# A change to a kernel

A Trainium2 kernel in raw Bass. Each change is traced through the code before it is run; then its result is given, and at the end why.

## The inputs

From the reference program:

~~~python
D_MODEL = 1024
BATCH = 1
SEQ = 256
DEPTH = 1
D_MIX = D_MODEL
ATTN_WIDTH = D_MIX // 2
N_DIFF_HEADS = 4
DIFF_HEAD_DIM = ATTN_WIDTH // (2 * N_DIFF_HEADS)
DIFF_V_DIM = 2 * DIFF_HEAD_DIM
ATTN_QK = N_DIFF_HEADS * 2 * DIFF_HEAD_DIM
POOL_WIDTH = D_MIX - ATTN_WIDTH
POOL_WINDOWS = (2, 4, 8, 16)
N_POOL_GROUPS = len(POOL_WINDOWS)
POOL_GROUP_DIM = POOL_WIDTH // N_POOL_GROUPS
D_IN_PROJ = 2 * ATTN_QK + ATTN_WIDTH + POOL_WIDTH
ROPE_THETA = 500000.0
ROPE_DIM = DIFF_HEAD_DIM // 4
Q_BLOCK = 128
N_EXPERTS = 32
TOP_K = 4
D_EXPERT = D_MODEL
SWIGLU_LIMIT = 7.0
SWIGLU_ALPHA = 1.702
MOE_BLOCK = 128
PLE_DIM = 256
EPS = 1e-6
N_Q_HEADS = 8
N_KV_HEADS = 2
GROUP = N_Q_HEADS // N_KV_HEADS
HEAD_DIM = 64
ROT_DIM = HEAD_DIM // 4
WINDOW = 128
ATTN_BLOCK = 128
ATTN_WIDTH_2 = N_Q_HEADS * HEAD_DIM
KV_WIDTH = N_KV_HEADS * HEAD_DIM
HGRN_HEADS = 4
HGRN_KEY_DIM = 128
HGRN_VAL_DIM = 128
HGRN_KEY_WIDTH = HGRN_HEADS * HGRN_KEY_DIM
HGRN_WIDTH = HGRN_HEADS * HGRN_VAL_DIM
def setup_inputs(seed=0):
    out = dict(first_inputs(seed))
    for name, value in second_inputs(seed + 1).items():
        if name != "x":
            out[name + "_2"] = value
    return out
def setup_inputs(seed=0):
    import zlib
    import numpy as np
    out = dict(_drawn_inputs(seed))
    spreads = {}
    factors = {'lam_k2': 5.372,
     'b_gate': 3.732,
     'b_up': 8.0,
     'b_down': 6.212,
     'ple_gate_norm': 6.747,
     'ple_post_norm': 5.24,
     'norm1_w_2': 4.134,
     'q_norm_w_2': 8.0,
     'k_norm_w_2': 7.299,
     'attn_sinks_2': 200.0,
     'hgrn_lower_bounds_2': 2.836,
     'hgrn_norm_w_2': 20.326,
     'b_router_group_2': 64.0,
     'b_router_expert_2': 64.0,
     'norm2_w_2': 8.0,
     'w_router_group_2': 3.638,
     'w_router_expert_2': 3.527,
     'w_gate_experts_2': 3.305,
     'w_up_experts_2': 3.115,
     'w_down_experts_2': 3.111}
    for name, (base, spread) in spreads.items():
        noise = np.random.default_rng([zlib.crc32(name.encode()), seed]).standard_normal(out[name].shape)
        drawn = base * np.exp(spread * noise) if base else spread * noise
        out[name] = __import__('jax').numpy.asarray(drawn.astype(out[name].dtype))
    for name, factor in factors.items():
        out[name] = (out[name] * factor).astype(out[name].dtype)
    return out
~~~

## The kernel

This version passes the check below. Parts that the changes do not touch are left out, as marked.

~~~python
import math
from contextlib import ExitStack
import numpy as np
import concourse.bass as bass
from concourse import mybir
from concourse.bass import ds
F32 = mybir.dt.float32
I32 = mybir.dt.int32
ALU = mybir.AluOpType
ACT = mybir.ActivationFunctionType
X = mybir.AxisListType.X
P = 128
T = 256
TT = T // P
D = 1024
DC = D // P
# ... lines 17 to 24 stand in the diff
ROPE_THETA = 500000.0
ROT = 16
SUB = 16
NSUB = T // SUB
LAMBDA_INIT = 0.8 - 0.6 * math.exp(-0.3 * 0)
A_NORM, F_NORM, G_NORM, N1_NORM, N2_NORM = range(5)
NORM_NTH = (1, 4, 5, 7, 10)
QK_NTH, SUB_NTH, EMB_NTH, QK2_NTH, HG_NTH = 2, 3, 6, 8, 9
def two_blocks(nc, w, out):
    ctx = ExitStack()
    sems = {}
    def sem(name):
        if name not in sems:
            sems[name] = ctx.enter_context(nc.semaphore(name))
        return sems[name]
    def sb(name, shape, dt=F32):
        return ctx.enter_context(nc.sbuf_tensor(name, shape, dt))
    with ctx:
        ring = sb("ring", [P, SLOTS, SLOT])
        h = sb("h", [P, TT, D])
        xs = sb("xs", [P, TT, D])
        xT = sb("xT", [P, DC, T])
        Z = sb("Z", [P, TT, 4864])
        scr = sb("scr", [P, 9216])
        ps = ctx.enter_context(nc.psum_tensor("ps", [P, 8, 512], F32))
        ident = sb("ident", [P, P])
        zeros = sb("zeros", [P, P])
        ones = sb("ones", [P, P])
        mask_own = sb("mask_own", [P, 2 * P])
        mask_win = sb("mask_win", [P, 2 * P])
        tri = sb("tri", [P, P])
        blk = sb("blk", [P, P])
        spread = sb("spread", [P, P + SUB - 1])
        iota = sb("iota", [P, CAP])
# ... lines 59 to 65 stand in the diff
        posf = sb("posf", [P, 2 * TT])
        ang = sb("ang", [P, 4, 8])
        red = sb("red", [P, 2, 4, 8])
        trig = sb("trig", [P, 2, 4, 8])
        qkw = sb("qkw", [P, 2, 64])
        qkw2 = sb("qkw2", [P, 2, 64])
        lams = sb("lams", [P, 4, 64])
        subln = sb("subln", [P, P])
        brt = sb("brt", [P, E])
        brt2 = sb("brt2", [P, 36])
        sinks = sb("sinks", [P, 8])
        lbc = sb("lbc", [P, 2, 4])
        lb = sb("lb", [P, 3, 4])
        hnorm = sb("hnorm", [P, P])
        st = sb("st", [P, 160])
        lst = sb("lst", [1, 48], I32)
        def bank(k):
            return ps[:, k, :]
# ... lines 84 to 86 left out
        qkT = scr[:, 0:2048].rearrange("p (g t) -> p g t", t=T)
        sc1 = scr[:, 2048:4096].rearrange("p (g k) -> p g k", k=T)
        sc0 = scr[:, 4096:5120].rearrange("p (g k) -> p g k", k=P)
        tmp = scr[:, 5120:6144]
        wT = scr[:, 6144:7680].rearrange("p (g q) -> p g q", q=P)
        poolT = scr[:, 7680:8704].rearrange("p (g t) -> p g t", t=T)
        poolM = Z[:, 0, 2048:4096].rearrange("p (s g t) -> p s g t", s=2, g=4)
        wpool = Z[:, 1, 2048:2560].rearrange("p (g d) -> p g d", g=4)
        pscale = Z[:, 1, 2560:3072]
        post = Z[:, 1, 3840:4864]
        bias_gu = Z[:, 0, 0:512]
        bias_dn = Z[0:E, 0, 2048:3072]
        act_g, act_t, act_h = (Z[:, 0, 3072 + 512 * k:3584 + 512 * k] for k in range(3))
        moe = Z[:, 1, :]
# ... lines 101 to 118 stand in the diff
        front = [cols("w_in", 512 * k, 512) for k in range(4)] + [cols("w_out", 512 * k, 512) for k in range(2)]
        def slot(s, c, n):
            return ring[:, s, 0:c * n].rearrange("p (c n) -> p c n", c=c)
        W2 = "w_in_2"
        middle = [(cols("w_ple_proj", 0, 1024), 4), (cols("w_ple_gate", 0, 512), 6), (cols("w_ple_gate", 512, 512), 8),
                  (cols(W2, 0, 512), 10), (cols(W2, 512, 256), 12), (cols(W2, 768, 512), 14),
# ... lines 125 to 132 left out
        HC = (4, 2)
        GATES = ("w_gate", "w_gate_experts_2")
        UPS = ("w_up", "w_up_experts_2")
        DOWNS = ("w_down", "w_down_experts_2")
# ... lines 137 to 139 left out
        def expert_loads(k, e, s0):
            def src(name, text, **sizes):
                return w[name][0, ds(e, 1)].rearrange(text, p=P, **sizes)
            if k == 0:
                loads = []
                for i, name in enumerate((GATES[0], UPS[0])):
                    for q in range(2):
                        v = src(name, "a (p c) n -> p (a c n)")
                        loads.append((s0 + 2 * i + q, ring[:, s0 + 2 * i + q, :], v[:, SLOT * q:SLOT * (q + 1)]))
                v = src(DOWNS[0], "a (j p c) n -> p j (a c n)", j=2)
                for j in range(2):
                    loads.append((s0 + 4 + j, ring[:, s0 + 4 + j, :], v[:, j, :]))
                return loads
            loads = []
            for q in range(2):
# ... lines 155 to 162 stand in the diff
        PAIR = (1, 2)
        NEXT = (["one_hot", "one_hot", "bias", "picked"], ["one_hot", "one_hot", "picked"])
        OWN = (["gated", "gated", "gate_min", "clip", "prod", "hidden", "hid"], ["gated", "gated", "prod", "hidden"])
        AHEAD = ("one_hot", "picked", "rows", "gathered", "turned")
        STEPS = {"act": ["rows", "sigmoid", "back", "hid", "y"], "pe": ["gathered", "turned", "back", "hid", "scattered"]}
        def count(k, q, who, step, p):
            if q[0] == "m":
                before = 0 if k == 0 else E + 1 if step in AHEAD else E
                return (2 if step in ("one_hot", "gated") else 1) * (p + 1 + before)
# ... lines 172 to 174 left out
        def done_by(q, who, step):
            return sem(f"m_{who}_{step}" if q[0] == "m" else q + who)
        def after(eng, k, q, who, step, p):
            eng.wait_ge(done_by(q, who, step), count(k, q, who, step, p))
# ... lines 179 to 205 left out
        def _(sp):
            for a in range(TT):
                sp.dma_start(h[:, a, :], w["x"][0, a * P:(a + 1) * P, :]).then_inc(sem("x_loaded"), 16)
            for k, name in enumerate(("attn_norm", "ffn_norm", "ple_gate_norm", "norm1_w_2", "norm2_w_2")):
                sp.dma_start(gcol[:, k, :], w[name][0].rearrange("(p c) -> p c", p=P)).then_inc(sem("gains_loaded"), 16)
            for s, (src, c, n) in enumerate(front):
                sp.dma_start(slot(s, c, n), src).then_inc(full[s], 16)
            def experts(k, first):
                for u in range(PAIR[k]):
                    for s, dst, src in expert_loads(k, u, PER[k] * u):
                        first(s)
                        sp.dma_start(dst, src).then_inc(full[s], 16)
                with sp.Fori(1, E // PAIR[k]) as n:
                    for u in range(PAIR[k]):
                        for s, dst, src in expert_loads(k, n * PAIR[k] + u, PER[k] * u):
                            sp.wait_ge(free[s], n + FREE0[k][s])
                            sp.dma_start(dst, src).then_inc(full[s], 16)
                sp.wait_ge(sem("list"), k + 1)
                n = sp.value_load(lst[0:1, 0:1], min_val=0, max_val=NLIST)
                with sp.If(n > 0):
                    with sp.Fori(0, n) as i:
                        e = sp.value_load(lst[0:1, ds(i + 1, 1)], min_val=0, max_val=E - 1)
                        seen = [0] * SLOTS
                        for s, dst, src in expert_loads(k, e, 0):
# ... lines 230 to 233 left out
                            sp.dma_start(dst, src).then_inc(sem(f"over_full{k}_{s}"), 16)
# ... lines 235 to 237 left out
            for i, ((src, c, n), _) in enumerate(middle):
# ... lines 239 to 243 left out
                sp.dma_start(slot(s, c, n), src).then_inc(full[s], 16)
            last_use = [max(x[1] for x in middle[s::SLOTS]) for s in range(SLOTS)]
            experts(1, lambda s: sp.wait_ge(sem("dense2"), last_use[s]))
            for a in range(TT):
                sp.wait_ge(sem("moe_out"), TT + a + 1)
# ... lines 249 to 251 left out
        def _(pool):
            done = [0]
            def step(ins):
                ins.then_inc(sem("pool_chain"), 1)
                done[0] += 1
                pool.wait_ge(sem("pool_chain"), done[0])
# ... lines 258 to 261 left out
            pool.affine_select(out=ident[:, :], in_=ident[:, :], compare_op=ALU.not_equal, fill=1.0, base=0,
                               pattern=[[-1, P]], channel_multiplier=1).then_inc(sem("ident"), 1)
            for k in range(ROT // 2):
                pool.memset(freq[:, k:k + 1], float(np.float32(ROPE_THETA) ** np.float32(-2 * k / ROT)))
# ... lines 266 to 273 left out
            select(mask_win[:, 0:P], ALU.is_gt, NEG, 0, [[1, P]], -1)
            select(tri[:, :], ALU.is_gt, 0.0, 0, [[1, P]], -1)
            select(blk[:, :], ALU.is_ge, 0.0, 0, [[-SUB, P // SUB], [0, SUB]], 1)
            select(blk[:, :], ALU.is_ge, 0.0, SUB - 1, [[SUB, P // SUB], [0, SUB]], -1)
            step(pool.iota(iota[:, :], pattern=[[1, CAP]], base=0, channel_multiplier=0,
# ... lines 279 to 286 stand in the diff
                for t in range(win - 1):
                    last = pool.memset(poolM[:, 0, g, t:t + 1], 1.0 / (t + 1))
                step(last)
                select(band, ALU.is_ge, 0.0, 0, [[-P, 2], [1, T]], -1)
                select(band, ALU.is_ge, 0.0, win - 1, [[P, 2], [-1, T]], 1)
            for s in range(2):
                v = poolM[:, s, :, s * P:(s + 1) * P]
                step(pool.tensor_tensor(v, v, ident[:, None, :].broadcast_to([P, 4, P]), ALU.subtract))
            pool.wait_ge(sem("ident"), 1)
            step(pool.tensor_tensor(sel[:, 0:E], ident[:, 0:E], ident[:, E:2 * E], ALU.add))
            for r in (2, 3):
                step(pool.tensor_tensor(sel[:, 0:E], sel[:, 0:E], ident[:, r * E:(r + 1) * E], ALU.add))
# ... lines 299 to 304 left out
            for dst, src in ((wrt[:, :, 0:E], w["w_router"][0].rearrange("(p c) e -> p c e", p=P)),
# ... lines 306 to 310 left out
                pool.dma_start(dst, src).then_inc(sem("router_loaded"), 16)
# ... lines 312 to 317 left out
            for dst, src in ((wrt[:, :, 0:4], w["w_router_group_2"][0].rearrange("(p c) e -> p c e", p=P)),
                             (wrt[:, :, 4:36], w["w_router_expert_2"][0].rearrange("(p c) e -> p c e", p=P))):
                pool.dma_start(dst, src).then_inc(sem("router_loaded"), 16)
        @block.scalar
        def _(act):
            def load(dst, src, name="small_loaded"):
                act.dma_start(dst, src, allow_slow_non_contiguous=src.shape[-1] * src.ap[-1][0] != src.shape[-1]).then_inc(sem(name), 16)
# ... lines 325 to 356 left out
            for j in range(8):
                act.wait_ge(sem("proj"), j + 1)
                act.copy(Z[:, j % 2, (j // 2) * 512:(j // 2 + 1) * 512], bank((4 + j) % 8)).then_inc(sem("z_copied"), 1)
# ... lines 360 to 363 left out
            for g in range(2):
                act.copy(poolT[:, 2 * g:2 * g + 2, :], bank(4 + g).rearrange("p (g t) -> p g t", g=2)).then_inc(sem("pool_copied"), 1)
# ... lines 366 to 380 left out
            act.copy(wT[:, 4:8, :], bank(5).rearrange("p (g q) -> p g q", g=4)).then_inc(sem("w_copied_act"), 1)
# ... lines 382 to 387 left out
            def experts(k, ready):
                norm((F_NORM, N2_NORM)[k], ready)
                if k == 1:
                    act.wait_ge(sem("group_max"), 1)
                    for a in range(TT):
                        act.activation(few[:, 100 + 4 * a:104 + 4 * a], logit[:, a, 0:4], ACT.Exp, bias=few[:, 8 + a:9 + a],
                                       accum_out=few[:, 12 + a:13 + a]).then_inc(sem("group_exp"), 1)
                act.wait_ge(sem("top"), k + 1)
                for a in range(TT):
                    act.activation(gat[:, a, :], logit[:, a, NR[k] - E:NR[k]], ACT.Exp, bias=few[:, a:a + 1])\
                        .then_inc(sem("gate_exp"), 1)
                if k == 0:
                    act.wait_ge(sem("gates_turned"), 1)
                    act.copy(gates_T, bank(7)[0:E, 0:T]).then_inc(sem("gates_copied"), 1)
                def sigmoid(q, p, n, s0):
                    if k == 0:
                        after(act, k, q, "dve", "gate_min", p)
# ... lines 405 to 424 stand in the diff
                    with act.Fori(0, E) as p:
                        sigmoid(q, p, p, 0)
                        leave_back(q, p)
                        leave_rows(q, p + 1)
                        leave_hid(q, p)
                        leave_y(q, p, p, 0)
                else:
                    def overlapped(p, n, s0, prev=None):
                        sigmoid(q, p, n, s0)
# ... lines 434 to 455 left out
            norm(G_NORM, lambda a: act.wait_ge(sem("moe_out"), a + 1))
            act.wait_ge(sem("p_turned"), 1)
            act.copy(pT, bank(4).rearrange("p (c t) -> p c t", c=2)).then_inc(sem("p_copied"), 1)
# ... lines 459 to 464 left out
            for b in range(4):
                n, a = b // 2, b % 2
                act.wait_ge(sem("dense2"), 5 + b)
                act.activation(xs[:, a, 512 * n:512 * (n + 1)], bank(4 + b), ACT.Sigmoid).then_inc(sem("ple_gate"), 1)
            norm(N1_NORM, lambda a: act.wait_ge(sem("embedded"), a + 1))
            def leave(i):
                act.wait_ge(sem("dense2"), 9 + i)
                b, a = bank(i % 4), i % 2
                if i < 2:
                    ins = act.copy(Z[:, a, 0:512].rearrange("p (i j d) -> p j i d", i=4, j=2),
                                   b.rearrange("p (j i d) -> p j i d", j=2, i=4))
                elif i < 4:
                    ins = act.copy(Z[:, a, 512:768], b[:, 0:256])
                elif i < 6:
                    ins = act.copy(hq[:, 512 * a:512 * (a + 1)], b)
                elif i < 8:
                    ins = act.activation(fg[:, 512 * a:512 * (a + 1)], b, ACT.Sigmoid)
                elif i < 12:
                    lo = 768 + 512 * ((i - 8) // 2)
                    ins = act.copy(Z[:, a, lo:lo + 512], b)
                else:
                    lo = 1792 + 512 * ((i - 12) // 2)
                    ins = act.activation(Z[:, a, lo:lo + 512], b, ACT.Sigmoid)
                ins.then_inc(sem("d2_copied"), 1)
# ... lines 489 to 495 left out
            act.activation(lb[:, 0, :], lb[:, 2, :], ACT.Sigmoid).then_inc(sem("lb_sig"), 1)
            act.wait_ge(sem("d2_copied"), 6)
            act.activation(xs[:, 0, :], hq, ACT.Sigmoid).then_inc(sem("q_sig"), 1)
# ... lines 499 to 501 left out
            for a in range(TT):
                act.activation(xs[:, 1, 512 * a:512 * (a + 1)], Z[:, a, 1280:1792], ACT.Sigmoid).then_inc(sem("g_sig"), 1)
# ... lines 504 to 517 left out
            act.copy(w_b[:, 0:512], bank(0)).then_inc(sem("oT_act"), 1)
# ... lines 519 to 526 left out
        def _(dve):
            done = [0]
            def step(ins):
                ins.then_inc(sem("dve_chain"), 1)
                done[0] += 1
                dve.wait_ge(sem("dve_chain"), done[0])
            tt, ts, stt = dve.tensor_tensor, dve.tensor_scalar, dve.scalar_tensor_tensor
            def norm(k):
                dve.wait_ge(sem("norm_sumsq"), 2 * (k + 1))
                ts(ms, ss, 1.0 / D, EPS, ALU.mult, ALU.add).then_inc(sem("mean_sq"), 1)
                dve.wait_ge(sem("root"), NORM_NTH[k])
                step(dve.reciprocal(rstd, rt))
                for a in range(TT):
                    ts(xs[:, a, :], h[:, a, :], rstd[:, a:a + 1], None, ALU.mult).then_inc(sem("norm_xs"), 1)
# ... lines 541 to 546 left out
            def head_rms(src, ngroup, width, junk, nth):
                step(tt(junk, src, src, ALU.mult))
                step(dve.tensor_reduce(qss[:, 0:ngroup], junk, X, ALU.add))
                ts(qms[:, 0:ngroup], qss[:, 0:ngroup], 1.0 / width, EPS, ALU.mult, ALU.add).then_inc(sem("mean_sq"), 1)
# ... lines 551 to 585 left out
            ts(red[:, :, :, :], red[:, :, :, :], pi, -pi, ALU.min, ALU.max).then_inc(sem("angles"), 1)
# ... lines 587 to 589 left out
            dve.tensor_reduce(lam[:, 0:2], lams[:, 0:4:2, :], X, ALU.add).then_inc(sem("lam_sums"), 1)
# ... lines 591 to 596 left out
            ts(qms, qss, 1.0 / 64, EPS, ALU.mult, ALU.add).then_inc(sem("mean_sq"), 1)
# ... lines 598 to 610 left out
            for a in range(TT):
                dve.wait_ge(sem("pool_y"), a + 1)
                tt(xs[:, a, 512:1024], bank(2 + a), pscale, ALU.mult).then_inc(sem("mix_ready"), 1)
# ... lines 614 to 620 left out
            ts(qss[:, 0:8], qrs[:, 0:8], -1.0, None, ALU.mult).then_inc(sem("row_max"), 1)
# ... lines 622 to 629 left out
            ts(qss[:, 8:16], qrs[:, 8:16], -1.0, None, ALU.mult).then_inc(sem("row_max"), 1)
# ... lines 631 to 648 left out
            for a in range(TT):
                tt(xs[:, a, 0:512].rearrange("p (g d) -> p g d", d=P), o[:, 4 * a:4 * a + 4, :],
                   subln[:, None, :].broadcast_to([P, 4, P]), ALU.mult).then_inc(sem("mix_ready"), 1)
# ... lines 652 to 660 left out
            def experts(k):
# ... lines 662 to 668 left out
                if k == 1:
# ... lines 670 to 681 left out
                    ts(few[:, 8:10], few[:, 4:6], -1.0, None, ALU.mult).then_inc(sem("group_max"), 1)
# ... lines 683 to 692 left out
                ts(few[:, 0:TT], top[:, :, 0], -1.0, None, ALU.mult).then_inc(sem("top"), 1)
# ... lines 694 to 696 left out
                step(dve.tensor_reduce(few[:, 2:4], gat[:, :, :], X, ALU.add))
                if k == 1:
                    dve.wait_ge(sem("group_exp"), TT)
                    step(tt(few[:, 2:4], few[:, 2:4], few[:, 12:14], ALU.mult))
                step(dve.reciprocal(few[:, 6:8], few[:, 2:4]))
                tt(gat[:, :, :], gat[:, :, :], few[:, 6:8, None].broadcast_to([P, TT, E]), ALU.mult)\
                    .then_inc(sem("gates"), 1)
                dve.wait_ge(sem("ranks"), k + 1)
# ... lines 705 to 727 stand in the diff
                        stage(dve, k, q, n, s0, "gate")
                        ts(act_g, bank(4), 7.0, None, ALU.min).then_inc(done_by(q, "dve", "gate_min"), 1)
                        stage(dve, k, q, n, s0, "up")
                        ts(act_h, bank(5), 7.0, -7.0, ALU.min, ALU.max).then_inc(done_by(q, "dve", "clip"), 1)
                        after(dve, k, q, "dve", "gate_min", p)
                        after(dve, k, q, "dve", "clip", p)
                        stt(out=act_h, in0=act_h, scalar=1.0, in1=act_g, op0=ALU.add, op1=ALU.mult)\
                            .then_inc(done_by(q, "dve", "prod"), 1)
                        after(dve, k, q, "dve", "prod", p)
                        after(dve, k, q, "act", "sigmoid", p)
# ... lines 738 to 746 stand in the diff
                        after(dve, k, q, "pe", "hid", p)
                        dve.tensor_copy(hid[:, 0:T], bank(5)[:, 0:T]).then_inc(done_by(q, "dve", "hid"), 1)
                q = f"m{k}_"
                choose(q, 0)
# ... lines 751 to 758 stand in the diff
                step(tt(few[0:E, 19:20], start, extra, ALU.add))
                within = few[0:E, 32:48]
                step(ts(few[0:E, 48:64], iota[0:E, 0:NLIST], few[0:E, 19:20], None, ALU.is_lt))
                step(ts(within, iota[0:E, 0:NLIST], start, None, ALU.is_ge))
                tt(within, within, few[0:E, 48:64], ALU.mult).then_inc(sem("within"), 1)
                dve.wait_ge(sem("rows"), k + 1)
                row = few[0:1, 64:112]
                step(dve.tensor_copy(row[:, 0:33], bank(5)[0:1, 96:129]))
                r1 = row[:, 17:33]
# ... lines 768 to 774 stand in the diff
                if k == 0:
                    with dve.Fori(0, E) as p:
                        gate(q, p, p, p)
                        choose(q, p + 1)
                        activate(q, p, p, 0)
                        choose_bias(q, p + 1)
                        leave(q, p)
                        gather(q, p + 1)
                    after(dve, k, q, "dve", "picked", E)
                else:
                    def overlapped(p, n, s0):
                        choose(q, p + 1)
                        if n is not None:
                            after(dve, k, q, "pe", "back", p - 1)
                        gate(q, p, p, p)
                        if n is not None:
                            after(dve, k, q, "pe", "hid", p - 1)
                        activate(q, p, n, s0)
# ... lines 793 to 796 left out
                        overlapped(2 * n + 2, n + 1, 0)
                    overlapped(E - 1, E // 2 - 1, 3)
                n = dve.value_load(lst[0:1, 0:1], min_val=0, max_val=NLIST)
                after(dve, k, q, "pe", "scattered", E - 1)
                q = f"o{k}_"
# ... lines 802 to 808 stand in the diff
                        gate(q, p, e, r)
                        activate(q, p, p, 0)
                        leave(q, p)
                        after(dve, k, q, "pe", "scattered", p)
# ... lines 813 to 820 stand in the diff
            ts(ms, ss, 1.0 / D, EPS, ALU.mult, ALU.add).then_inc(sem("mean_sq"), 1)
            dve.wait_ge(sem("root"), EMB_NTH)
            step(dve.reciprocal(rstd, rt))
            for a in range(TT):
                step(stt(out=emb[:, a, :], in0=ps[:, 2 * a:2 * a + 2, :].rearrange("p b n -> p (b n)"),
                         scalar=rstd[:, a:a + 1], in1=post, op0=ALU.mult, op1=ALU.mult))
            for b in range(4):
                n, a = b // 2, b % 2
                r = slice(512 * n, 512 * (n + 1))
                dve.wait_ge(sem("ple_gate"), b + 1)
                step(tt(emb[:, a, r], emb[:, a, r], xs[:, a, r], ALU.mult))
                ins = tt(h[:, a, r], h[:, a, r], emb[:, a, r], ALU.add)
                if n == 0:
                    step(ins)
                else:
                    ins.then_inc(sem("embedded"), 1)
# ... lines 837 to 843 left out
            ts(qms[:, 0:20], qss[:, 0:20], 1.0 / 64, EPS, ALU.mult, ALU.add).then_inc(sem("mean_sq"), 1)
# ... lines 845 to 851 left out
            for k in range(3):
                dve.wait_ge(sem("qk_turned"), 4 + k + 1)
                if k < 2:
                    ins = dve.tensor_copy(qT2[:, :, k * P:(k + 1) * P], bank(4 + k).rearrange("p (i t) -> p i t", i=4))
                else:
                    ins = dve.tensor_copy(kT2, bank(6)[:, 0:T])
                ins.then_inc(sem("qk2_copied"), 1)
# ... lines 859 to 879 left out
            for a, sc in enumerate((sA0, sA1)):
# ... lines 881 to 884 left out
                ts(qss[:, 8 * a:8 * a + 8], m, -1.0, None, ALU.mult).then_inc(sem("row_max"), 1)
# ... lines 886 to 912 left out
            for a in range(TT):
                dve.wait_ge(sem("pv"), 2 + a + 1)
                tt(ao[:, a, :].rearrange("p (g d) -> p g d", d=64), bank(6 + a).rearrange("p (g d) -> p g d", d=64),
                   qrs[:, 8 * a:8 * a + 8, None].broadcast_to([P, 8, 64]), ALU.mult).then_inc(sem("branch_ready"), 1)
# ... lines 917 to 957 left out
            for g in range(2):
                tt(r_q[:, 512 * g:512 * (g + 1)].rearrange("p (g t) -> p g t", g=4), bank(4 + 2 * g).rearrange("p (g t) -> p g t", g=4),
                   blk[:, None, :].broadcast_to([P, 4, P]), ALU.mult).then_inc(sem("intra"), 1)
# ... lines 961 to 973 left out
            for b in range(4):
# ... lines 975 to 977 left out
                tt(xs[:, a, r], bank(b), Z[:, a, 1792 + 512 * n:2304 + 512 * n], ALU.mult).then_inc(sem("branch_a"), 1)
# ... lines 979 to 982 left out
            for b in range(4):
# ... lines 984 to 988 left out
                tt(xs[:, a, r], xs[:, a, r], t, ALU.add).then_inc(sem("mixed"), 1)
# ... lines 990 to 1000 left out
        def _(pe):
# ... lines 1002 to 1010 left out
            pe.wait_ge(sem("ident"), 1)
# ... lines 1012 to 1030 left out
            for k in range(4):
                for i in range(4):
                    lo = 512 * (k % 2) + P * i
# ... lines 1034 to 1059 left out
            for k, (a, kt) in enumerate(((0, 0), (1, 0), (1, 1))):
                pe.wait_ge(sem("w_ready"), a + 1)
                for i in range(4):
                    src = (sc0, sc1)[a][:, i, kt * P:(kt + 1) * P]
# ... lines 1064 to 1087 left out
            def experts(k):
                norm((F_NORM, N2_NORM)[k])
                pe.wait_ge(sem("norm_xT"), 4 * (F_NORM, N2_NORM)[k] + 4)
# ... lines 1091 to 1096 left out
                pe.wait_ge(sem("norm_xT"), 4 * (F_NORM, N2_NORM)[k] + 4)
# ... lines 1098 to 1105 left out
                    last = pe.matmul(bank(5)[0:E, 64:65], msk[:, a], ones[:, 0:1], start=a == 0, stop=a == TT - 1)
                last.then_inc(sem("ranks"), 1)
                if k == 0:
                    pe.wait_ge(sem("gates"), 1)
                    for a in range(TT):
                        last = pe.transpose(bank(7)[0:E, a * P:(a + 1) * P], gat[:, a], ident[:, :])
# ... lines 1112 to 1127 stand in the diff
                        last = pe.matmul(dst[CAP * j:CAP * (j + 1)], lhsT, rhs(j), start=start, stop=True,
                                         skip_group_check=True)
                    return last
                def gate_up(q, p, s0, filled, freed):
                    after(pe, k, q, "dve", "picked", p)
                    if k == 0:
                        after(pe, k, q, "dve", "bias", p)
                        for r in range(4):
                            rows32 = slice(E * r, E * (r + 1))
                            pe.matmul(bank(4 + r // 2)[CAP * (r % 2):CAP * (r % 2 + 1)], pick_bias[rows32, :], bias_gu[rows32, :],
                                      start=True, stop=True, skip_group_check=True)
                        for i, b in enumerate((4, 5)):
                            for s in range(2):
                                filled(2 * i + s)
                                v = slot(s0 + 2 * i + s, 4, 1024)
                                for c in range(4):
                                    last = halves(bank(b), picked[:, (2 * c + s) * CAP:(2 * c + s + 1) * CAP],
                                                  lambda j: v[:, c, 512 * j:512 * (j + 1)], False)
                                last.then_inc(freed(2 * i + s), 1)
                        return
                    for s in range(2):
# ... lines 1149 to 1190 stand in the diff
                    hid_turn(q, p)
                    down(q, p, s0, filled, freed)
                    scatter(q, p)
                def main(n, s0):
                    def filled(s):
                        pe.wait_ge(full[s0 + s], 16 * LOADS[k][s] * (n + 1) + 16 * FULL0[k][s0 + s])
                    return s0, filled, lambda s: free[s0 + s]
# ... lines 1198 to 1200 left out
                pe.wait_ge(sem("extra"), k + 1)
                pe.matmul(bank(5)[0:E, 72:73], tri[0:E, 0:E], few[0:E, 17:18], start=True, stop=True)\
                    .then_inc(sem("starts"), 1)
                pe.wait_ge(sem("within"), k + 1)
                row = bank(5)[0:1, 96:129]
                pe.matmul(row[:, 0:1], ones[0:E, 0:1], few[0:E, 17:18], start=True, stop=True)
                pe.matmul(row[:, 1:17], pcol[0:E, :], few[0:E, 32:48], start=True, stop=True)
                pe.matmul(row[:, 17:33], few[0:E, 18:19], few[0:E, 32:48], start=True, stop=True)\
                    .then_inc(sem("rows"), 1)
# ... lines 1210 to 1255 left out
                with pe.If(n > 0):
                    with pe.Fori(0, n) as p:
                        def filled(s):
                            pe.wait_ge(sem(f"over_full{k}_{s}"), 16 * LOADS[k][s] * (p + 1))
                        def freed(s):
                            return sem(f"over_free{k}_{s}")
# ... lines 1262 to 1287 left out
            for b in range(4):
# ... lines 1289 to 1291 left out
                dense(bank(4 + b), tile(a), lambda c: v[:, c, :], DC).then_inc(sem("dense2"), 1)
            norm(N1_NORM)
            pe.wait_ge(sem("norm_xT"), 4 * N1_NORM + 4)
            def project(i):
# ... lines 1296 to 1302 left out
                if i in (4, 5, 6, 7):
                    for x in range(2):
                        lo = (2 * a + x) * P
# ... lines 1306 to 1341 left out
            for k in range(6):
# ... lines 1343 to 1349 left out
                for i in range(4):
                    src = sA0[:, g0 + i, :] if k < 2 else sA1[:, g0 + i, (k // 2 - 1) * P:(k // 2) * P]
# ... lines 1352 to 1383 left out
            def update(i):
# ... lines 1385 to 1387 left out
                src = (ke_even, ke_odd)[i % 2]
# ... lines 1389 to 1392 left out
            def inter(i):
                pe.wait_ge(sem("state"), 4 * i)
                for n in range(4):
                    lo = (n % 2) * T + SUB * i
                    last = pe.matmul(bank(n // 2)[:, lo:lo + SUB], states[:, i % 4, n * P:(n + 1) * P],
                                     q_e[:, n * T + SUB * i:n * T + SUB * (i + 1)], start=False, stop=True,
                                     skip_group_check=True)
# ... lines 1400 to 1428 left out
            for n in range(4):
                for a in range(TT):
                    lo = n * T + a * P
# ... lines 1432 to 1464 left out
            for b in range(4):
# ... lines 1466 to 1468 left out
                dense(bank(4 + b), tile(a), lambda c: v[:, c, :], DC).then_inc(sem("dense2"), 1)
# ... lines 1470 to 1490 left out
~~~

## The check

Each version is built for the chip and then run in the instruction-level simulator with its race detector on. The run must end, and the outputs must be finite and agree with the reference within bounds. A version can fail by a data race, a semaphore race, a deadlock, NaN or inf, wrong values, a read of memory that it has not written, or a refusal by the build. The simulator fills memory that was never written with NaN and refuses most reads of bytes that still belong to an earlier tile.

## Change 1, to the kernel above

~~~diff
--- before.py
+++ after.py
@@ -17,8 +17,9 @@
 EPS = 1e-6
 NEG = -1.0e30
 E = 32
-CAP = 64
-ROUNDS = T // CAP
+CAP, CAP2 = 64, 32
+CAPS = (CAP, CAP2)
+ROUNDS = (T // CAP, T // CAP2)
 NLIST = 16
 SLOTS = 6
 SLOT = 4096
@@ -59,7 +60,7 @@
         sel = sb("sel", [P, E + 1])
         pcol = sb("pcol", [P, 1])
         par = sb("par", [P, 2])
-        thr = sb("thr", [P, ROUNDS - 1])
+        thr = sb("thr", [P, sum(ROUNDS) - 2])
         gcol = sb("gcol", [P, 5, DC])
         freq = sb("freq", [P, ROT // 2])
         posi = sb("posi", [P, 2 * TT], I32)
@@ -101,18 +102,18 @@
         wrt = moe[:, 0:288].rearrange("p (c e) -> p c e", c=DC)
         logit = moe[:, 288:360].rearrange("p (a e) -> p a e", a=TT)
         msk, gat, eqs, pre = (moe[:, 360 + 64 * k:424 + 64 * k].rearrange("p (a e) -> p a e", a=TT) for k in range(4))
-        rank = moe[:, 616:872].rearrange("p (a r) -> p a r", a=TT)
-        top = moe[:, 872:888].rearrange("p (a k) -> p a k", a=TT)
-        few = moe[:, 888:1000]
-        one_hot = moe[:, 1000:1128].rearrange("p (a s) -> p a s", a=TT)
-        gated = moe[:, 1128:1384].rearrange("p (a j s) -> p a j s", a=TT, j=2)
-        back = moe[:, 1384:1640]
-        picked = moe[:, 1640:2152]
-        hid = moe[:, 2152:2664]
-        y = moe[:, 2664:3176]
-        pick_bias = moe[:, 3176:3176 + CAP]
-        gates_T = moe[0:E, 3240:3240 + T]
-        rows = (scr[:, 1024:1536], moe[:, 3176:3688])
+        rank = moe[:, 616:1128].rearrange("p (a r) -> p a r", a=TT)
+        top = moe[:, 1128:1144].rearrange("p (a k) -> p a k", a=TT)
+        few = moe[:, 1144:1256]
+        one_hot = moe[:, 1256:1384].rearrange("p (a s) -> p a s", a=TT)
+        gated = moe[:, 1384:1640].rearrange("p (a n) -> p a n", a=TT)
+        back = moe[:, 1640:1896]
+        picked = moe[:, 1896:2408]
+        hid = moe[:, 2408:2920]
+        y = moe[:, 2920:3432]
+        pick_bias = moe[:, 3432:3432 + CAP]
+        gates_T = moe[0:E, 3496:3496 + T]
+        rows = (scr[:, 1024:1536], moe[:, 3432:3688])
         def cols(name, lo, n):
             src = w[name][0].rearrange("(p c) n -> p c n", p=P)
             return src[:, :, lo:lo + n], src.shape[1], n
@@ -155,8 +156,8 @@
                 for i, name in enumerate((GATES[1], UPS[1])):
                     v = src(name, "a (p c) n -> p (a c n)")
                     loads.append((s0 + q, ring[:, s0 + q, 2048 * i:2048 * (i + 1)], v[:, 2048 * q:2048 * (q + 1)]))
-            v = src(DOWNS[1], "a (j p c) n -> p j (a c n)", j=2)
-            loads.append((s0 + 2, ring[:, s0 + 2, :].rearrange("p (j n) -> p j n", j=2), v))
+            v = src(DOWNS[1], "a (j p) n -> p (a j) n")
+            loads.append((s0 + 2, ring[:, s0 + 2, :].rearrange("p (j n) -> p j n", j=4), v))
             return loads
         LOADS = ((1,) * 6, (2, 2, 1))
         LAST = ({"gate": 1, "up": 3, "down": 5}, {"gate_up": 1, "down": 2})
@@ -279,8 +280,10 @@
                            allow_small_or_imprecise_dtypes=True))
             step(pool.iota(pcol[:, :], pattern=[[1, 1]], base=0, channel_multiplier=1,
                            allow_small_or_imprecise_dtypes=True))
-            for k in range(ROUNDS - 1):
+            for k in range(ROUNDS[0] - 1):
                 pool.memset(thr[:, k:k + 1], float(CAP * (k + 1)))
+            for k in range(ROUNDS[1] - 1):
+                pool.memset(thr[:, ROUNDS[0] - 1 + k:ROUNDS[0] + k], float(CAP2 * (k + 1)))
             for g, win in enumerate((2, 4, 8, 16)):
                 band = poolM[:, :, g, :]
                 step(pool.memset(band, 1.0 / win))
@@ -405,20 +408,20 @@
                         act.activation(act_t, act_g, ACT.Sigmoid, scale=1.702).then_inc(done_by(q, "act", "sigmoid"), 1)
                     else:
                         stage(act, k, q, n, s0, "gate_up")
-                        act.activation(act_t[:, 0:256], bank(4)[:, 0:256], ACT.Sigmoid).then_inc(done_by(q, "act", "sigmoid"), 1)
+                        act.activation(act_t[:, 0:128], bank(4)[:, 0:128], ACT.Sigmoid).then_inc(done_by(q, "act", "sigmoid"), 1)
                 def leave_back(q, p):
                     after(act, k, q, "pe", "back", p)
                     act.copy(back, bank(7)[:, 0:T]).then_inc(done_by(q, "act", "back"), 1)
                 def leave_hid(q, p):
                     after(act, k, q, "pe", "hid", p)
-                    lo = T if k == 0 else 0
-                    act.copy(hid[:, lo:lo + T], bank(7)[:, T:2 * T]).then_inc(done_by(q, "act", "hid"), 1)
+                    lo, n = ((T, T), (0, P))[k]
+                    act.copy(hid[:, lo:lo + n], bank(7)[:, T:T + n]).then_inc(done_by(q, "act", "hid"), 1)
                 def leave_y(q, p, n, s0):
                     stage(act, k, q, n, s0, "down")
-                    act.copy(y, bank((7, 5)[k])).then_inc(done_by(q, "act", "y"), 1)
+                    act.copy(y[:, 0:(512, 256)[k]], bank((7, 5)[k])[:, 0:(512, 256)[k]]).then_inc(done_by(q, "act", "y"), 1)
                 def leave_rows(q, p):
                     after(act, k, q, "pe", "gathered", p)
-                    act.copy(rows[k], bank(6)).then_inc(done_by(q, "act", "rows"), 1)
+                    act.copy(rows[k], bank(6)[:, 0:(512, 256)[k]]).then_inc(done_by(q, "act", "rows"), 1)
                 q = f"m{k}_"
                 leave_rows(q, 0)
                 if k == 0:
@@ -705,23 +708,27 @@
                 base = pre
                 rk = bank(5)[:, 0:TT * E].rearrange("p (a e) -> p a e", a=TT)
                 step(stt(out=base, in0=rk, scalar=1.0, in1=msk[:, :, :], op0=ALU.add, op1=ALU.mult))
-                for r in range(ROUNDS):
-                    step(ts(rank[:, :, E * r:E * (r + 1)], base, -1.0 - CAP * r, None, ALU.add))
+                for r in range(ROUNDS[k]):
+                    step(ts(rank[:, :, E * r:E * (r + 1)], base, -1.0 - CAPS[k] * r, None, ALU.add))
                 def choose(q, r):
                     for a in range(TT):
-                        ts(one_hot[:, a], iota[:, :], rank[:, a, ds(r, 1)], None, ALU.is_equal)\
+                        ts(one_hot[:, a, 0:CAPS[k]], iota[:, 0:CAPS[k]], rank[:, a, ds(r, 1)], None, ALU.is_equal)\
                             .then_inc(done_by(q, "dve", "one_hot"), 1)
                 def choose_bias(q, e):
                     if k == 0:
                         dve.tensor_copy(pick_bias, sel[:, ds(e, 1)].broadcast_to([P, CAP])).then_inc(done_by(q, "dve", "bias"), 1)
                 def gather(q, p):
                     after(dve, k, q, "pe", "turned", p)
-                    tt(picked.rearrange("p (c j s) -> p c j s", c=4, j=2), bank(6).rearrange("p (c j s) -> p c j s", c=4, j=2),
-                       gcol[:, (F_NORM, N2_NORM)[k], :].rearrange("p (j c) -> p c j", j=2)[:, :, :, None].broadcast_to([P, 4, 2, CAP]),
-                       ALU.mult).then_inc(done_by(q, "dve", "picked"), 1)
+                    c = (4, 2)[k]
+                    by_chunk = dict(c=c, j=DC // c)
+                    tt(picked[:, 0:DC * CAPS[k]].rearrange("p (c j s) -> p c j s", **by_chunk),
+                       bank(6)[:, 0:DC * CAPS[k]].rearrange("p (c j s) -> p c j s", **by_chunk),
+                       gcol[:, (F_NORM, N2_NORM)[k], :].rearrange("p (j c) -> p c j", **by_chunk)[:, :, :, None]
+                       .broadcast_to([P, c, DC // c, CAPS[k]]), ALU.mult).then_inc(done_by(q, "dve", "picked"), 1)
                 def gate(q, p, e, r):
                     for a in range(TT):
-                        ts(gated[:, a], iota[:, None, :].broadcast_to([P, 2, CAP]), rank[:, a, ds(r, 1)],
+                        ts(gated[:, a].rearrange("p (j s) -> p j s", s=CAPS[k]),
+                           iota[:, None, 0:CAPS[k]].broadcast_to([P, P // CAPS[k], CAPS[k]]), rank[:, a, ds(r, 1)],
                            gat[:, a, ds(e, 1)], ALU.is_equal, ALU.mult).then_inc(done_by(q, "dve", "gated"), 1)
                 def activate(q, p, n, s0):
                     if k == 0:
@@ -738,9 +745,9 @@
                         tt(act_h, act_h, act_t, ALU.mult).then_inc(done_by(q, "dve", "hidden"), 1)
                     else:
                         after(dve, k, q, "act", "sigmoid", p)
-                        tt(act_g[:, 0:256], act_t[:, 0:256], bank(4)[:, 0:256], ALU.mult).then_inc(done_by(q, "dve", "prod"), 1)
+                        tt(act_g[:, 0:128], act_t[:, 0:128], bank(4)[:, 0:128], ALU.mult).then_inc(done_by(q, "dve", "prod"), 1)
                         after(dve, k, q, "dve", "prod", p)
-                        tt(act_h[:, 0:256], act_g[:, 0:256], bank(4)[:, 256:512], ALU.mult)\
+                        tt(act_h[:, 0:128], act_g[:, 0:128], bank(4)[:, 128:256], ALU.mult)\
                             .then_inc(done_by(q, "dve", "hidden"), 1)
                 def leave(q, p):
                     if k == 0:
@@ -751,8 +758,9 @@
                 choose_bias(q, 0)
                 cnt, extra, start = few[0:E, 16:17], few[0:E, 17:18], few[0:E, 18:19]
                 step(dve.tensor_copy(cnt, bank(5)[0:E, 64:65]))
-                step(ts(few[0:E, 20:20 + ROUNDS - 1], thr[0:E, :], cnt, None, ALU.is_lt))
-                dve.tensor_reduce(extra, few[0:E, 20:20 + ROUNDS - 1], X, ALU.add).then_inc(sem("extra"), 1)
+                over = few[0:E, 20:19 + ROUNDS[k]]
+                step(ts(over, thr[0:E, 0:ROUNDS[0] - 1] if k == 0 else thr[0:E, ROUNDS[0] - 1:], cnt, None, ALU.is_lt))
+                dve.tensor_reduce(extra, over, X, ALU.add).then_inc(sem("extra"), 1)
                 dve.wait_ge(sem("starts"), k + 1)
                 step(dve.tensor_copy(start, bank(5)[0:E, 72:73]))
                 dve.wait_ge(sem("extra"), k + 1)
@@ -768,7 +776,7 @@
                 step(tt(r1, iota[0:1, 0:NLIST], r1, ALU.subtract))
                 step(ts(r1, r1, 1.0, float(E), ALU.add, ALU.mult))
                 step(tt(r1, r1, row[:, 1:17], ALU.add))
-                step(ts(r1, r1, float(ROUNDS * E - 1), None, ALU.min))
+                step(ts(r1, r1, float(ROUNDS[k] * E - 1), None, ALU.min))
                 dve.tensor_copy(lst[0:1, 0:33], row[:, 0:33]).then_inc(sem("list"), 1)
                 dve.wait_ge(sem("gates"), k + 1)
                 gather(q, 0)
@@ -802,7 +810,7 @@
                 with dve.If(n > 0):
                     with dve.Fori(0, n) as p:
                         e = dve.value_load(lst[0:1, ds(p + 1, 1)], min_val=0, max_val=E - 1)
-                        r = dve.value_load(lst[0:1, ds(p + 17, 1)], min_val=0, max_val=ROUNDS * E - 1)
+                        r = dve.value_load(lst[0:1, ds(p + 17, 1)], min_val=0, max_val=ROUNDS[k] * E - 1)
                         choose(q, r)
                         choose_bias(q, e)
                         gather(q, p)
@@ -813,8 +821,12 @@
                 if k == 0:
                     dve.wait_ge(sem("down_bias"), 1)
                 for a in range(TT):
-                    tt(h[:, a, :], ps[:, 2 * a:2 * a + 2, :].rearrange("p b n -> p (b n)"), h[:, a, :], ALU.add)\
-                        .then_inc(sem("moe_out"), 1)
+                    if k == 0:
+                        ins = tt(h[:, a, :], ps[:, 2 * a:2 * a + 2, :].rearrange("p b n -> p (b n)"), h[:, a, :], ALU.add)
+                    else:
+                        row = h[:, a, :].rearrange("p (t n) -> p t n", t=4)
+                        ins = tt(row, ps[:, 0:4, 256 * a:256 * (a + 1)], row, ALU.add)
+                    ins.then_inc(sem("moe_out"), 1)
             experts(0)
             norm(G_NORM)
             dve.wait_ge(sem("emb_sumsq"), 2)
@@ -1112,16 +1124,18 @@
                     last.then_inc(sem("gates_turned"), 1)
                 def gather_rows(q, p):
                     after(pe, k, q, "dve", "one_hot", p)
+                    n, c = CAPS[k], (4, 2)[k]
                     for a in range(TT):
-                        for j in range(2):
-                            last = pe.matmul(bank(6)[CAP * j:CAP * (j + 1)].rearrange("p (q c) -> p q c", c=4), one_hot[:, a],
-                                             xs[:, a, :].rearrange("p (q c) -> p q c", c=DC)[:, :, 4 * j:4 * j + 4],
+                        for j in range(DC // c):
+                            last = pe.matmul(bank(6)[n * j:n * (j + 1), 0:P * c].rearrange("p (q c) -> p q c", c=c), one_hot[:, a, 0:n],
+                                             xs[:, a, :].rearrange("p (q c) -> p q c", c=DC)[:, :, c * j:c * (j + 1)],
                                              start=a == 0, stop=a == TT - 1, skip_group_check=True)
                     last.then_inc(done_by(q, "pe", "gathered"), 1)
                 def turn_rows(q, p):
                     after(pe, k, q, "act", "rows", p)
-                    for c in range(4):
-                        last = pe.transpose(bank(6)[:, c * P:(c + 1) * P], rows[k][:, c:512:4], ident[:, :])
+                    n = (4, 2)[k]
+                    for c in range(n):
+                        last = pe.transpose(bank(6)[:, c * P:(c + 1) * P], rows[k][:, c:n * P:n], ident[:, :])
                     last.then_inc(done_by(q, "pe", "turned"), 1)
                 def halves(dst, lhsT, rhs, start):
                     for j in range(2):
@@ -1149,42 +1163,58 @@
                         filled(s)
                         v = ring[:, s0 + s, :].rearrange("p (g c n) -> p g c n", g=2, c=4)
                         for c in range(4):
-                            chunk = 2 * c + s
-                            last = halves(bank(4).rearrange("p (g n) -> p g n", g=2),
-                                          picked[:, chunk * CAP:(chunk + 1) * CAP],
-                                          lambda j: v[:, :, c, 256 * j:256 * (j + 1)], s == 0 and c == 0)
+                            chunk = 4 * (c % 2) + 2 * s + c // 2
+                            for t in range(4):
+                                last = pe.matmul(bank(4)[CAP2 * t:CAP2 * (t + 1), 0:2 * P].rearrange("p (g n) -> p g n", g=2),
+                                                 picked[:, chunk * CAP2:(chunk + 1) * CAP2], v[:, :, c, P * t:P * (t + 1)],
+                                                 start=s == 0 and c == 0, stop=True, skip_group_check=True)
                         last.then_inc(freed(s), 1)
                 def back_turn(q, p):
                     after(pe, k, q, "dve", "gated", p)
                     for a in range(TT):
-                        last = pe.transpose(bank(7)[:, a * P:(a + 1) * P], gated[:, a].rearrange("p j s -> p (j s)"), ident[:, :])
+                        last = pe.transpose(bank(7)[:, a * P:(a + 1) * P], gated[:, a], ident[:, :])
                     last.then_inc(done_by(q, "pe", "back"), 1)
                 def hid_turn(q, p):
                     after(pe, k, q, "dve", "hidden", p)
-                    for c in range(HC[k]):
+                    for c in range(HC[0] if k == 0 else 0):
                         dst = bank(5)[:, c * P:(c + 1) * P] if c < HC[k] - 2 else bank(7)[:, T + c % 2 * P:T + (c % 2 + 1) * P]
                         last = pe.transpose(dst, act_h[:, c:FF[k] // 2:HC[k]], ident[:, :])
+                    if k == 1:
+                        last = pe.transpose(bank(7)[:, T:T + P], act_h[:, 0:P], ident[:, :])
                     last.then_inc(done_by(q, "pe", "hid"), 1)
                 def down(q, p, s0, filled, freed):
                     after(pe, k, q, "act", "hid", p)
-                    if k == 0:
-                        after(pe, k, q, "dve", "hid", p)
+                    if k == 1:
+                        filled(2)
+                        v = slot(s0 + 2, 4, 1024)
+                        for j in range(4):
+                            for t in range(4):
+                                last = pe.matmul(bank(5)[CAP2 * t:CAP2 * (t + 1), 0:T], hid[:, CAP2 * j:CAP2 * (j + 1)],
+                                                 v[:, j, T * t:T * (t + 1)], start=j == 0, stop=True, skip_group_check=True)
+                        last.then_inc(freed(2), 1)
+                        return
+                    after(pe, k, q, "dve", "hid", p)
                     for g in range(2):
-                        if k == 0 or g == 0:
-                            filled(4 + g if k == 0 else 2)
-                        v = slot(s0 + 4 + g, 4, 1024) if k == 0 else slot(s0 + 2, 4, 1024)[:, 2 * g:2 * g + 2, :]
-                        for c in range(HC[k]):
-                            last = halves(bank((7, 5)[k]), hid[:, c * P + CAP * g:c * P + CAP * (g + 1)],
+                        filled(4 + g)
+                        v = slot(s0 + 4 + g, 4, 1024)
+                        for c in range(HC[0]):
+                            last = halves(bank(7), hid[:, c * P + CAP * g:c * P + CAP * (g + 1)],
                                           lambda j: v[:, c, 512 * j:512 * (j + 1)], g == 0 and c == 0)
-                        if k == 0 or g == 1:
-                            last.then_inc(freed(4 + g if k == 0 else 2), 1)
+                        last.then_inc(freed(4 + g), 1)
                 def scatter(q, p):
                     after(pe, k, q, "act", "back", p)
                     after(pe, k, q, "act", "y", p)
-                    for a in range(TT):
-                        for j in range(2):
-                            last = pe.matmul(bank(2 * a + j), back[CAP * j:CAP * (j + 1), a * P:(a + 1) * P],
-                                             y[CAP * j:CAP * (j + 1), :], start=False, stop=True, skip_group_check=True)
+                    if k == 0:
+                        for a in range(TT):
+                            for j in range(2):
+                                last = pe.matmul(bank(2 * a + j), back[CAP * j:CAP * (j + 1), a * P:(a + 1) * P],
+                                                 y[CAP * j:CAP * (j + 1), :], start=False, stop=True, skip_group_check=True)
+                    else:
+                        for i in range(2 * 4):
+                            t, a = i % 4, i // 4
+                            r = slice(CAP2 * t, CAP2 * (t + 1))
+                            last = pe.matmul(bank(t)[:, 256 * a:256 * (a + 1)], back[r, a * P:(a + 1) * P],
+                                             y[r, 0:T], start=False, stop=True, skip_group_check=True)
                     last.then_inc(done_by(q, "pe", "scattered"), 1)
                 def rest(q, p, s0, filled, freed):
                     after(pe, k, q, "act", "back", p)
~~~

### Trace

1. Hunks in order.
 - Constants: `CAPS = (64, 32)`, `ROUNDS = (4, 8)`. `thr` grows from 3 to 10 columns.
 - `moe` regions: `rank` doubles and everything after it shifts by 256; `gated` becomes [P, 2, 128]; `rows[1]` is 256 wide.
 - Down load of block 2: row order becomes `(j p)`, slot `s0 + 2`.
 - Pool: seven more memsets of `thr`.
 - Scalar: narrower sigmoid, `hid`, `y` and `rows` copies for k=1 (banks 4, 7, 5, 6).
 - Vector: `rank`, `choose`, `gather`, `gate`, `activate`, `over`, clamp, `r`, and the final add for k=1.
 - Tensor: `gather_rows`, `turn_rows`, `gate_up`, `back_turn`, `hid_turn`, `down`, `scatter` for k=1 (banks 0 to 7).

2. `thr`: `sum(ROUNDS) - 2` = 10. Block 1 fills columns 0 to 2. The second loop writes `ROUNDS[0] - 1 + k:ROUNDS[0] + k`: first 3:4 with 32, middle 6:7 with 128, last 9:10 with 224. The read `thr[0:E, 3:]` has seven columns and `over = few[0:E, 20:27]` also seven; for k=0 both have three. `few` 20:27 lies clear of 16:20 and 32:64. The new memsets stand before the stepped `band` memset on the same Pool queue, written by the same Pool cores per partition as the old ones. The later Pool-to-Vector handoff is in lines left out.

3. Layout: 616+512=1128, +16=1144, +112=1256, +128=1384, +256=1640, +256=1896, +512=2408, +512=2920, +512=3432. `pick_bias` ends at 3496, `gates_T` at 3752, below `post` at 3840. `rows[1]` 3432:3688 overlaps only those two, both used by k=0 alone. Is another user of `Z[:, 1]` inside 3496:3752 during block 1? The printed views show `wpool`, `pscale` and `post` only; lines 84-86 are left out.

4. `rank` holds 2×256. For k=1, r=0 writes 0:32 with offset -1, r=4 writes 128:160 with -129, r=7 writes 224:256 with -225. The list clamp 255 and the load's `max_val` 255 stay inside. The one-round-ahead `choose(q, p + 1)` at p=31 reads column 32, written at r=1. Unselected tokens have base 0 and give negative ranks, never equal to iota.

5. `gather_rows`, k=1: n=32, c=2, four j. Output `bank(6)[32j:32j+32, 0:256]`, lhsT [128, 32], rhs [128, 128, 2]: 256 columns. Do four `start=True` matmuls in one bank clear each other? The Trainium skill (PSUM) states that the zero region is bank by written quadrants; each j owns one quadrant, so a=0 starts and a=1 adds. Column tiles 0/32/64/96 are legal positions on the TensorE page. Row 32j+s, column 2q+c' is feature 8q+2j+c'.

6. `turn_rows`: `rows[1][:, c:256:2]` is [128, 128], giving bank 6 column 128c'+32j+s. Vector `gather` views 256 columns as c=2, j=4, s=32, and `gcol` as `(j c)` with the same sizes: gain 2j+c'. They agree. For k=0 the sizes reduce to 4, 2, 64. `turned` still orders the read, and the Scalar `rows` increment orders the overwrite of bank 6.

7. `gate_up`: slot s holds weight chunks 4s+c. Feature 4s+c equals 2j+c' with c'=c%2, j=2s+c//2, so the index in `picked` is 4c'+j. `chunk = 4 * (c % 2) + 2 * s + c // 2` is that. s=0,c=0: 0; s=0,c=3: 5, feature 2·1+1=3; s=1,c=3: 7, feature 7. Output quadrant t covers hidden columns 128t to 128t+127, gate at 0:128 and up at 128:256. Each quadrant starts at s=0,c=0, then accumulates.

8. `activate`: sigmoid, `prod` and `hidden` read bank 4 columns 0:128, 0:128 and 128:256, all 128 partitions written by step 7. Each instruction takes one PSUM tensor. The sigmoid, prod and hidden counts are unchanged.

9. `hid_turn`, k=1: the loop is empty, then one transpose of `act_h[:, 0:P]` to bank 7 256:384, so `last` exists. `leave_hid` copies exactly 128 columns to `hid[:, 0:128]`. Column 32t+s, partition n' is hidden 128t+n'.

10. `down`: lhsT `hid[:, 32j:32j+32]` needs weight rows 128j+p. The load `"a (j p) n -> p (a j) n"` gives j=4 and those rows, [128, 4, 1024], matching the ring view of 4096. a has size 1 and stride 4 times that of j, so `(a j)` merges. It is still one DMA, matching `LOADS` 1, one `filled(2)`, one `freed(2)`. Output `bank(5)[32t:32t+32, 0:256]` is feature 256t+n'; j=0 starts each quadrant. `leave_y` reads those 256 columns. The wait on Vector `hid` stays for k=0 only, where Vector writes it.

11. `gate` and `back`: k=1 views `gated[:, a]` as j=4, s=32, with iota broadcast to [P, 4, 32]; k=0 as 2×64. The transpose puts slot s at partitions 32t+s for every t. In `scatter`, `back[r]` and `y[r]` both start at 32t, a 32-row tile.

12. Do different row tiles write one bank at once, which the Trainium skill (PSUM) names as a collision? i=0..3 go to banks 0..3 with t=0..3; i=4..7 repeat with columns 256:512. Bank t only ever meets row tile t, in this and every later expert. That closes it. `start=False` relies on a prior clear or zero of banks 0-3, which stands in lines left out; the footprint, four whole banks, is the same as before.

13. Final add: `ps[:, 0:4, 256a:256(a+1)]` as [128, 4, 256] against h as `(t n)`: bank t is feature 256t+n. Right for both a. It follows the scattered waits; Vector alone reads there. `row` is rebound after its last use.

14. Does the list fit? `n` is loaded with `max_val=NLIST` = 16. Extra rounds are the sum of ceil(count/32)-1. With two experts per token there are 512 picks, so below 16. With four there are 1024, and the sum could pass 16. The choice for block 2 is in lines 670-692, left out; `TOP_K = 4` is printed, but block 2's expert width of 512 shows the printed constants do not cover its MoE. This stays open.

15. Run-ahead: bank 4, 5, 6 and 7 handoffs keep their increments and counts; `one_hot` and `gated` still increment twice per p. `OWN` and `PAIR` are untouched, so no wait lost its partner.

16. Nothing printed fails. The riskiest new access is the four-way scatter, closed by `t, a = i % 4, i // 4` with `bank(t)`. The leftover doubt is the overflow list's capacity, which would show as an out-of-range value or wrong results. The forecast is a pass.

Verdict before the run: it passes the check (chance of passing: 82 in 100).

### Result

The version passed the check. It also gave the right result on a Trainium2 chip.

## Why change 1 passed

A near version failed with a data race:

~~~text
PsumBankConflict: PSUM bank conflict (core 0): PE WRITE(ps) and the earlier PE WRITE(ps) both use PSUM bank 2, partitions 0-31, and nothing orders them: the earlier instruction is PE instruction #3346 and engine PE is only synchronized with PE instructions through #3341. PSUM collision: two Tensor Engine matmuls from different row tiles (stationary operands at SBUF partitions 32 and 0, tiling mode 32x128) write the same PSUM bank quadrant (partitions 0-127 and 0-127) without ordering. The PE array runs different row tiles of one tiling mode concurrently; on trn2 this is NRT error 1004 (PSUM_COLLISION) at 4 or more fp32 columns per matmul and silently wrong sums at 1-2 columns.
[cut]
~~~

From that version to this one:

~~~diff
--- before.py
+++ after.py
@@ -822,6 +822,10 @@
                     dve.wait_ge(sem("down_bias"), 1)
                 for a in range(TT):
-                    tt(h[:, a, :], ps[:, 2 * a:2 * a + 2, :].rearrange("p b n -> p (b n)"), h[:, a, :], ALU.add)\
-                        .then_inc(sem("moe_out"), 1)
+                    if k == 0:
+                        ins = tt(h[:, a, :], ps[:, 2 * a:2 * a + 2, :].rearrange("p b n -> p (b n)"), h[:, a, :], ALU.add)
+                    else:
+                        row = h[:, a, :].rearrange("p (t n) -> p t n", t=4)
+                        ins = tt(row, ps[:, 0:4, 256 * a:256 * (a + 1)], row, ALU.add)
+                    ins.then_inc(sem("moe_out"), 1)
             experts(0)
             norm(G_NORM)
@@ -1208,7 +1212,7 @@
                     else:
                         for i in range(2 * 4):
-                            t, a = i % 4, (i // 4 + i) % TT
+                            t, a = i % 4, i // 4
                             r = slice(CAP2 * t, CAP2 * (t + 1))
-                            last = pe.matmul(bank(2 * a + t // 2)[:, T * (t % 2):T * (t % 2 + 1)], back[r, a * P:(a + 1) * P],
+                            last = pe.matmul(bank(t)[:, 256 * a:256 * (a + 1)], back[r, a * P:(a + 1) * P],
                                              y[r, 0:T], start=False, stop=True, skip_group_check=True)
                     last.then_inc(done_by(q, "pe", "scattered"), 1)
~~~

The risk lies in `scatter` for k=1. Its eight matmuls take their operands from `back[r, ...]` and `y[r, 0:T]` at partitions 32t, so each t is its own row tile. The PSUM page and the message give the rule: different row tiles must not write one bank quadrant at once. The message adds that the array runs row tiles of one tiling mode concurrently.

The passing code sends tile t to `bank(t)`, with `t, a = i % 4, i // 4`. Banks 0 to 3 therefore each meet one row tile, for both a and for every expert.

The near version used `bank(2 * a + t // 2)` with `a = (i // 4 + i) % TT`. There i=1 gives t=1, a=1, bank 2, and i=4 gives t=0, a=1, bank 2. Those are stationary partitions 32 and 0 in bank 2, as the message states; the pair is likely this one, since ids are not mapped to lines. Its columns differed (256:512 against 0:256), but the conflict goes by bank and quadrant.

The final add changes with it: `ps[:, 0:4, 256 * a:256 * (a + 1)]` reads the new layout. In `scatter` for k=0, `bank(2 * a + j)` meets only row tile j.

The trace in hindsight. The forecast was right. Step 12 decided it: i=0..3 go to banks 0 to 3, and i=4..7 return to the same bank with the same tile. One step was incomplete, though not false as to named views: step 3 says "The printed views show `wpool`, `pscale` and `post` only", but printed copies such as `Z[:, j % 2, ...]` and `leave` also write `Z[:, 1]`.

Steps 2, 3, 12 and 14 rest partly on left-out lines (the `thr` handoff, other users of `Z[:, 1]`, the clearing of banks 0 to 3, block 2's choice of experts). The pass settles the first three for this run. Step 14's list capacity is settled for the check's inputs.

To carry over. When a change splits matmuls into 32-row tiles, list the row tile, PSUM bank and quadrant of every matmul across the whole loop, and check that no bank quadrant receives two row tiles of one tiling mode with nothing ordering them, even at disjoint columns.
